# A change to a kernel

A Trainium2 kernel in Tile. Each change is traced through the code before it is run; then its result is given, and at the end why.

## The inputs

From the reference program:

~~~python
D_MODEL = 1024
BATCH = 1
SEQ = 2048
DEPTH = 1
CHUNK = 64
ATT_HEADS = 8
ATT_HEAD_DIM = 64
ATT_WIDTH = ATT_HEADS * ATT_HEAD_DIM
N_PREV_CHUNKS = 8
BAND_CHUNKS = N_PREV_CHUNKS + 1
REL_CLIP = 256
SSD_HEAD_DIM = 64
SSD_WIDTH = D_MODEL
SSD_HEADS = SSD_WIDTH // SSD_HEAD_DIM
SSD_GROUPS = 2
SSD_STATE = 128
SSD_CONV = 4
SSD_CHUNK = CHUNK
CONV_DIM = SSD_WIDTH + 2 * SSD_GROUPS * SSD_STATE
MIX_WIDTH = ATT_WIDTH + SSD_WIDTH
IN_PROJ = 3 * ATT_WIDTH + SSD_WIDTH + CONV_DIM + SSD_HEADS
SPLITS = [ATT_WIDTH, 2 * ATT_WIDTH, 3 * ATT_WIDTH,
          3 * ATT_WIDTH + SSD_WIDTH,
          3 * ATT_WIDTH + SSD_WIDTH + CONV_DIM]
D_FF = 4 * D_MODEL
EPS = 1e-5
kernel_name = "hymba_chunkattn_ssd_sqrelu_block"
_drawn_inputs = setup_inputs
def setup_inputs(seed: int = 0) -> dict:
    key = jax.random.key(seed)
    ks = jax.random.split(key, 16)
    f32 = jnp.float32
    x = jax.random.normal(ks[0], (BATCH, SEQ, D_MODEL), f32)
    norm_mix_w = 1.0 + 0.05 * jax.random.normal(ks[1], (DEPTH, D_MODEL), f32)
    w_in = jax.random.normal(ks[2], (DEPTH, D_MODEL, IN_PROJ), f32) * D_MODEL ** -0.5
    rel_bias = 0.1 * jax.random.normal(ks[3], (DEPTH, 2 * REL_CLIP + 1, ATT_HEADS), f32)
    conv_w = jax.random.normal(ks[4], (DEPTH, SSD_CONV, CONV_DIM), f32) * SSD_CONV ** -0.5
    conv_b = 0.01 * jax.random.normal(ks[5], (DEPTH, CONV_DIM), f32)
    dt0 = jnp.exp(jax.random.uniform(ks[6], (DEPTH, SSD_HEADS), f32,
                                     minval=np.log(1e-3), maxval=np.log(1e-1)))
    dt_bias = dt0 + jnp.log(-jnp.expm1(-dt0))
    a_log = jnp.log(jax.random.uniform(ks[7], (DEPTH, SSD_HEADS), f32, minval=1.0, maxval=16.0))
    d_skip = 1.0 + 0.1 * jax.random.normal(ks[8], (DEPTH, SSD_HEADS), f32)
    ssd_norm_w = 1.0 + 0.05 * jax.random.normal(ks[9], (DEPTH, SSD_WIDTH), f32)
    w_out = jax.random.normal(ks[10], (DEPTH, MIX_WIDTH, D_MODEL), f32) * MIX_WIDTH ** -0.5
    norm_mlp_w = 1.0 + 0.05 * jax.random.normal(ks[11], (DEPTH, D_MODEL), f32)
    w_ff1 = jax.random.normal(ks[12], (DEPTH, D_MODEL, D_FF), f32) * D_MODEL ** -0.5
    w_ff2 = jax.random.normal(ks[13], (DEPTH, D_FF, D_MODEL), f32) * D_FF ** -0.5
    norm_final_w = 1.0 + 0.05 * jax.random.normal(ks[14], (D_MODEL,), f32)
    return {"x": x, "norm_mix_w": norm_mix_w, "w_in": w_in, "rel_bias": rel_bias,
            "conv_w": conv_w, "conv_b": conv_b, "dt_bias": dt_bias, "a_log": a_log,
            "d_skip": d_skip, "ssd_norm_w": ssd_norm_w, "w_out": w_out,
            "norm_mlp_w": norm_mlp_w, "w_ff1": w_ff1, "w_ff2": w_ff2,
            "norm_final_w": norm_final_w}
def setup_inputs(seed=0):
    import zlib
    import numpy as np
    out = dict(_drawn_inputs(seed))
    spreads = {}
    factors = {'rel_bias': 8.0, 'conv_b': 5.615}
    for name, (base, spread) in spreads.items():
        noise = np.random.default_rng([zlib.crc32(name.encode()), seed]).standard_normal(out[name].shape)
        drawn = base * np.exp(spread * noise) if base else spread * noise
        out[name] = __import__('jax').numpy.asarray(drawn.astype(out[name].dtype))
    for name, factor in factors.items():
        out[name] = (out[name] * factor).astype(out[name].dtype)
    return out
~~~

## The kernel

This version passes the check below. Parts that the changes do not touch are left out, as marked.

~~~python
from contextlib import ExitStack
import concourse.bass as bass
import concourse.tile as tile
from concourse import mybir
from concourse.masks import make_identity
from concourse._compat import with_exitstack
F = mybir.dt.float32
R = mybir.dt.float32r
AF = mybir.ActivationFunctionType
ALU = mybir.AluOpType
PSUM = bass.MemoryType.PSUM
DRAM = bass.MemoryType.DRAM
TC = dict(schedule_with_timeline_sim=True)
P = 128
D = 1024
T = 2048
TH = 1024
NKT = D // P
HEADS = 8
FF = 4096
EPS = 1e-5
C_MIX, C_MLP, C_FIN, C_SSD, C_CW, C_CB, C_DS, C_AL, C_DTB = 0, 8, 16, 24, 32, 80, 92, 100, 116
NPAR = 120
FILL_0, FILL_1, FILL_A, FILL_Y = 3000, 4800, 880, 2100
FIRST = 2000
XB = 2
DT1, DT1B, DT2 = 32000, 10000, 5000
SSD0 = 13000
AHEAD, SKIP = 3, 2
HEAD = ((0, 512), (512, 1024))
W1, SQ = 7, 4
PA = {"P1": "A11", "P2": "A12", "P3": "S4", "P4": "A22", "P5": "S1", "P6": "S2", "P7": "S3"}
PB = {"P1": "B11", "P2": "B21", "P3": "B22", "P4": "T4", "P5": "T1", "P6": "T2", "P7": "T3"}
ON = {"P2": "P1", "P3": "P5", "P4": "P7"}
BLK = ("A21", "A22", "A11", "A12")
SUMS = {"B11": 0, "B22": 1, "T1": 2, "T3": 3, "B21": 4, "T2": 5, "T4": 6}
# ... lines 37 to 40 left out
FREED = (4, 5, 0, 2, 3, 1, 7, 6)
class Gemms:
    def __init__(self, load, split):
        self.load_, self.split_ = load, split
        self.units, self.at, self.gen = [], 0, None
        self.raw, self.w = {}, {}
        self.limit, self.due, self.held = None, 0, []
        self.horizon = 0
    def add(self, src, fn):
        self.units.append((src, fn))
    def load(self, i):
        if i < self.horizon and i not in self.raw and self.units[i][0] is not None:
            self.raw[i] = self.load_(self.units[i][0])
    def split(self, i):
        if i < self.horizon and i not in self.w and self.units[i][0] is not None:
            self.load(i)
            self.w[i] = self.split_(self.raw[i])
# ... lines 58 to 74 left out
    def fill(self, ns):
        self.due += ns
        while self.due > 0 and self.at < self.limit:
            self.due -= self.step() or 0
        self.due = min(self.due, 0)
    def finish(self, n):
        self.due = 0
        while self.at < n:
            self.step()
    def hold(self):
        while self.step() is not None:
            pass
        self.held.append(self.gen)
        self.gen = None
        self.at += 1
    def weave(self, n):
        for i in range(self.at, self.at + n):
            self.split(i)
        self.load(self.at + n)
        self.load(self.at + n + 1)
        gens = [self.units[i][1](*self.w.get(i, ())) for i in range(self.at, self.at + n)]
        yield
        left = list(gens)
        while left:
            left = [gen for gen in left if next(gen, None) is not None]
            yield
        for i in range(n):
            self.split(self.at + n + i)
        self.held += gens
        self.at += n
    def release(self, order=None):
        for i in order or range(len(self.held)):
            for _ in self.held[i]:
                pass
        self.held = []
@with_exitstack
def hymba(ctx, tc, xT, win, wdt, wout, w1, w2, par, rel, out):
    nc = tc.nc
    pe, act, dve, pool, sp = nc.tensor, nc.scalar, nc.vector, nc.gpsimd, nc.sync
    ctx.enter_context(tc.manual_schedule(engines={mybir.EngineType.PE}))
    def open_pool(name, side="left", space=None):
        es = ExitStack()
        kw = dict(name=name, bufs=1, reuse_waits="tile")
        if space is not None:
            kw["space"] = space
        else:
            kw["side"] = side
        return es, es.enter_context(tc.tile_pool(**kw))
    def bsl(b, n=512):
        return slice(b * n, (b + 1) * n)
    const = ctx.enter_context(tc.tile_pool(name="const", bufs=1, side="right"))
    wp = ctx.enter_context(tc.tile_pool(name="wp", bufs=1, side="right"))
    wq = ctx.enter_context(tc.tile_pool(name="wq", bufs=1, side="left"))
    dt_pool = ctx.enter_context(tc.tile_pool(name="dtp", bufs=1, side="right"))
    dram = ctx.enter_context(tc.tile_pool(name="dram", bufs=1, space=DRAM))
    def stream(src=None, shape=(P, TH), name="strm"):
        t = wp.tile(list(shape), F, name=name, tag="strm", bufs=2)
        if src is not None:
            sp.dma_start(t, src)
        return t
    ident = const.tile([P, P], F, name="ident")
    make_identity(nc, ident)
    ones = const.tile([P, P], F, name="ones")
    pool.memset(ones, 1.0)
    tri = const.tile([P, P], F, name="tri")
# ... lines 140 to 142 left out
    pr = const.tile([P, NPAR], F, name="pr")
    hcw = const.tile([P, 60], F, name="hcw")
    nmlp = const.tile([P, 8], F, name="nmlp")
    nega = const.tile([P, 16], F, name="nega")
    halo = const.tile([P, 12, 3], F, name="halo")
    pool.memset(halo, 0.0)
    state = [const.tile([P, 512], F, name=f"state{g}") for g in range(2)]
    def w_tile(name):
        return wq.tile([P, 8, P], R, name=name, tag="w", bufs=8)
    def parts(t):
        return t[:, 0], t[:, 1]
    h_d = dram.tile([2, NKT, P, TH], F, name="h_d")
    y_d = dram.tile([2, 8, P, TH], F, name="y_d")
    a_d = dram.tile([2, 4, P, TH], F, name="a_d")
    f_d = dram.tile([2, 4, 7, P, 4, 512], F, name="f_d")
    k_d = dram.tile([4, P, 2, 512], F, name="k_d")
    v_d = dram.tile([4, P, 4 * 256], F, name="v_d")
    cs_d = dram.tile([2, P, P], F, name="cs_d")
    def load_small():
        sp.dma_start(pr, par)
        act.activation(hcw, pr[:, C_CW:C_CW + 60], AF.Copy, scale=0.5)
        act.activation(nmlp, pr[:, C_MLP:C_MLP + 8], AF.Copy, scale=-1.0)
    def load_wd(s):
        wdtr = stream(wdt, (P, NKT, 16), "wdtr")
        wd = s.wd = dt_pool.tile([P, NKT, 48], R, name="wd")
        act.activation(wd[:, :, 0:16], wdtr, AF.Copy)
        act.activation(wd[:, :, 16:32], wdtr, AF.Copy, scale=0.0)
        dve.tensor_tensor(wd[:, :, 32:48], wdtr, wd[:, :, 0:16].bitcast(F), op=ALU.subtract)
    def split(hi, lo, raw):
        act.activation(hi, raw, AF.Copy)
        dve.tensor_tensor(lo, raw, hi.bitcast(F), op=ALU.subtract)
    def w_load(src):
        raw = wp.tile([P, 8, P], F, name="wraw", tag="wraw", bufs=2)
        sp.dma_start(raw, src)
        return raw
    def w_split(raw):
        hi, lo = w_tile("whi"), w_tile("wlo")
        split(hi, lo, raw)
        return hi, lo
    gm = Gemms(w_load, w_split)
    MM = 213
    def mm3(ps, terms, first=True, last=True, on=False):
        n = 3 * len(terms)
        i = 0
        for (wh, wl, xh, xl) in terms:
            for a, b in ((wh, xh), (wh, xl), (wl, xh)):
                pe.matmul(ps, a, b, start=(first and i == 0), stop=(last and i == n - 1),
                          skip_group_check=on)
                i += 1
            yield 3 * MM
    def rsqrt(v, r, t):
        act.activation(r, v, AF.Ln)
        act.activation(r, r, AF.Exp, scale=-0.5)
        act.activation(t, r, AF.Square)
        dve.tensor_tensor(t, t, v, op=ALU.mult)
        dve.tensor_scalar(t, t, -0.5, 1.5, op0=ALU.mult, op1=ALU.add)
        dve.tensor_tensor(r, r, t, op=ALU.mult)
    def split_scaled(src, w, hi, lo):
        act.activation(hi, src, AF.Copy, scale=w)
        dve.scalar_tensor_tensor(lo, src, w, hi.bitcast(F), op0=ALU.mult, op1=ALU.subtract)
    def split_loads(tile_, srcs):
        pairs = [parts(tile_()) for _ in srcs]
        for (_, lo), src in zip(pairs, srcs):
            sp.dma_start(lo.bitcast(F), src)
        def splits():
            for hi, lo in pairs:
                split(hi, lo, lo.bitcast(F))
                yield
        return pairs, splits()
    def x_tiles(s):
        return [s.xp.tile([P, 2, TH], R, name="x", tag="x", bufs=NKT) for _ in range(NKT)]
    def norm_rows(p_, ss, n, tp, q=None, scale=1.0 / D):
        sums = p_[:, 504:512] if p_.shape[1] == 512 else p_[:, 1016:1024]
        ss = ss if isinstance(ss, list) else [ss]
        for i, part in enumerate(ss):
            for t in range(n):
                pe.matmul(sums[:, t:t + 1], part[:, bsl(t, P)], ones[:, 0:1], start=(i == t == 0),
                          stop=(i == len(ss) - 1 and t == n - 1))
        v, r, t_, dg = tp(n)
        if q is None:
            dve.tensor_scalar(v, sums[:, 0:n], scale, EPS, op0=ALU.mult, op1=ALU.add)
        else:
            dve.tensor_tensor(v, sums[:, 0:n], q[0], op=ALU.mult)
            dve.tensor_scalar(v, v, scale, EPS, op0=ALU.mult, op1=ALU.add)
        act.activation(r, v, AF.Sqrt)
        dve.reciprocal(r, r)
        dve.tensor_tensor(t_, r, r, op=ALU.mult)
        dve.tensor_tensor(t_, t_, v, op=ALU.mult)
        dve.tensor_scalar(t_, t_, -0.5, 1.5, op0=ALU.mult, op1=ALU.add)
        if q is not None:
            dve.tensor_tensor(r, r, q[1], op=ALU.mult)
        dve.tensor_tensor(r, r, t_, op=ALU.mult)
        dve.tensor_tensor(dg, ident.unsqueeze(1).broadcast_to([P, n, P]),
                          r.unsqueeze(2).broadcast_to([P, n, P]), op=ALU.mult)
        yield
        dg = dg.rearrange("p a b -> p (a b)")
        for c in range(0, n * P, 512):
            w = min(512, n * P - c)
            pe.matmul(p_[:, c:c + w], ones, dg[:, c:c + w], start=True, stop=True)
        yield p_
    class H:
        pass
    hs = [H(), H()]
    def x_terms(s, wh, wl, c):
        return [(wh[:, kt, :], wl[:, kt, :], s.xh[kt][:, c], s.xl[kt][:, c]) for kt in range(NKT)]
    def cuts(s, ranges=((0, 512), (512, TH))):
        return [(c0 // 512, slice(c0 % 512, (c1 - 1) % 512 + 1), slice(c0, c1)) for c0, c1 in ranges]
    def in_proj(s, wh, wl, read, hold=None, ranges=((0, 512), (512, TH))):
        ps = {}
        wide = s.ps.tile([P, 2, 512], F, name="mw", tag="A", bufs=2) if hold == "A" else None
        for b, pc, c in cuts(s, ranges):
            if b not in ps:
                ps[b] = wide[:, b, :] if hold == "A" else s.ps.tile([P, 512], F, name="mm", tag="mm", bufs=2)
# ... lines 256 to 262 left out
    def u_dt(s):
        def fn():
            s.dtr = stream(None, (16, TH), "dtr")
            ps = {}
            for b, pc, c in cuts(s, s.head):
                if b not in ps:
                    ps[b] = s.ps.tile([P, 512], F, name="mm", tag="mm", bufs=2)
# ... lines 270 to 278 left out
    def u_conv(s, ci, keep):
        def fn(wh, wl):
            us = []
            def read(b, p_):
                if b == 0:
                    us.append(s.sa.tile([P, 1028], F, name="u", tag="u", bufs=2))
                    dve.tensor_copy(us[0][:, 0:3], halo[:, ci, :])
                act.activation(us[0][:, 3 + 512 * b:515 + 512 * b], p_, AF.Copy)
# ... lines 287 to 293 left out
            if ci < 8:
                o = s.sa.tile([P, TH], F, name="xs", tag="xs", bufs=8)
            else:
                o = s.sw.tile([P, TH], F, name="bc", tag="bc", bufs=4)
# ... lines 298 to 302 left out
            th = s.sa.tile([P, TH], F, name="th", tag="th", bufs=2)
# ... lines 304 to 307 left out
    def u_z(s, g, j):
        def fn(wh, wl):
            if g == 0:
                o = s.xs[0][j]
            elif j < 2:
                o = s.sw.tile([P, TH], F, name="sz", tag="bc", bufs=4)
            else:
                o = s.sa.tile([P, TH], F, name="sz", tag="xs", bufs=8)
            def read(b, p_):
                th = s.sw.tile([P, 512], F, name="zt", tag="yt", bufs=3)
                act.activation(th, p_, AF.Tanh, scale=0.5)
                y = o[:, bsl(b)]
                if g:
                    dve.scalar_tensor_tensor(y, th, 1.0, p_, op0=ALU.add, op1=ALU.mult)
                else:
                    dve.scalar_tensor_tensor(y, p_, 0.5, y, op0=ALU.mult, op1=ALU.mult)
                    dve.scalar_tensor_tensor(y, th, 1.0, y, op0=ALU.add, op1=ALU.mult)
# ... lines 325 to 329 left out
    def squares(s, g):
        xs = s.xs[g]
        s.yacc = s.sa.tile([P, 1028], F, name="yacc", tag="u", bufs=2)[:, :TH]
        act.activation(s.yacc, xs[0], AF.Square)
        for j in range(1, 4):
            sq = s.sa.tile([P, TH], F, name="ysq", tag="th", bufs=2)
            act.activation(sq, xs[j], AF.Square)
            dve.tensor_tensor(s.yacc, s.yacc, sq, op=ALU.add)
    def group_norm(s, g):
        xs = s.xs[g]
        r = s.sa.tile([P, 1028], F, name="yr", tag="u", bufs=2)[:, :TH]
        v = s.sw.tile([P, TH], F, name="rv", tag="rn", bufs=1)
        for b in range(2):
            p_ = s.ps.tile([P, 512], F, name="sB", tag="B", bufs=2)
            pe.matmul(p_, ones, s.yacc[:, bsl(b)], start=True, stop=True)
            dve.tensor_scalar(v[:, bsl(b)], p_, 1.0 / 512, EPS, op0=ALU.mult, op1=ALU.add)
        t = s.sa.tile([P, TH], F, name="rt", tag="th", bufs=2)
# ... lines 347 to 351 left out
    def u_group_norm(s, g):
        def fn():
            group_norm(s, g)
            yield 1800
        return fn
    def u_q(s, p):
        def fn(wh, wl):
            def read(b, p_):
                if b == 0:
                    s.qh[p] = [s.aw.tile([P, TH], R, name="qhh", tag="q", bufs=6) for _ in range(2)]
                    s.ql[p] = [s.aw.tile([P, TH], R, name="qll", tag="q", bufs=6) for _ in range(2)]
                for hd in range(2):
                    sl = slice(64 * hd, 64 * hd + 64)
                    hh, ll = s.qh[p][hd], s.ql[p][hd]
                    for o in range(2):
                        act.activation(hh[64 * o:64 * o + 64, bsl(b)], p_[sl, :], AF.Copy, scale=-0.125)
                    for o in range(2):
                        dve.scalar_tensor_tensor(ll[64 * o:64 * o + 64, bsl(b)], p_[sl, :], -0.125,
                                                 hh[sl, bsl(b)].bitcast(F), op0=ALU.mult, op1=ALU.subtract)
            yield from in_proj(s, wh, wl, read, "A" if p == 0 else None)
        return fn
    def u_k(s, p):
        def fn(wh, wl):
            def read(b, p_):
                if b == 0:
                    s.ks[p] = [s.kp.tile([P, 1536], R, name="ks", tag="ks", bufs=3) for _ in range(2)]
# ... lines 378 to 391 left out
    def u_v(s, p):
        def fn(wh, wl):
            vfs = []
            def read(b, p_):
                vf = s.al.tile([P, 512], F, name="vf", tag="vf", bufs=2)
                act.activation(vf, p_, AF.Copy)
                vfs.append(vf)
            yield from in_proj(s, wh, wl, read, "A" if p == 0 else None)
            vt = s.vt[p] = s.aw.tile([P, 12, 2, 2, 64], R, name="vt", tag="vt", bufs=2)
# ... lines 401 to 403 left out
            for b in range(2):
                vp = s.ps.tile([P, 512], F, name="sB", tag="B", bufs=2)
# ... lines 406 to 415 left out
    def u_wo_y(s, d):
        def fn(wh, wl):
            hx = stream(xT[d * P:(d + 1) * P, s.t0:s.t0 + TH])
            def terms(b, js):
                return [(wh[:, i, :], wl[:, i, :], s.ym[i][0][:, bsl(b)], s.ym[i][1][:, bsl(b)]) for i in js]
            ps = [s.ps.tile([P, 512], F, name="mm", tag="mm", bufs=2) for _ in range(2)]
# ... lines 422 to 434 left out
    def u_wo_a(s, dd):
        def fn(wh, wl):
            hs_, X = [], {n: (s.X[n][0][:, dd, :], s.X[n][1][:, dd, :]) for n in s.X}
            def tmp(name):
                return s.mp.tile([P, 512], F, name=name, tag="xt", bufs=5)
            def parts_of(n, src, w):
                split_scaled(src, w, *X[n])
            for z in range(2):
# ... lines 443 to 445 left out
                else:
                    hx = s.vp.tile([P, TH], F, name="hx", tag="h", bufs=2)
                    sp.dma_start(hx, h_d[s.hf, d])
                p_ = s.ps.tile([P, 2, 512], F, name="mf", tag="M", bufs=4)
# ... lines 450 to 479 left out
    def sum_a(n, o, v):
        a, b, op = {"S1": ("A21", "A22", ALU.add), "S2": ("S1", "A11", ALU.subtract),
                    "S3": ("A21", "A11", ALU.subtract), "S4": ("A12", "S2", ALU.subtract)}[n]
        o = {"S1": o, "S2": v.get("S1"), "S3": v.get("A21"), "S4": v.get("S2")}[n]
        dve.tensor_tensor(o, v[a], v[b], op=op)
        v[n] = o
    class Step1:
        def __init__(self, s, mp):
            self.s, self.mp, self.t, self.v = s, mp, {}, {}
        def load(self, i):
            raw = w_load(w1[self.mp, i]).rearrange("p (a b) c -> p a (b c)", a=2)
            self.v.update(zip((("A21", "A11"), ("A22", "A12"))[i], parts(raw)))
        def tile(self, n):
            self.t[n] = w_tile("w1").rearrange("p (a b) c -> p a (b c)", a=2)
        def split(self, n):
            if n[0] == "S":
                sum_a(n, self.s.vp.tile([P, 512], F, name="s1", tag="s1", bufs=1) if n == "S1" else None, self.v)
            if n not in self.t:
                self.tile(n)
            split(*parts(self.t[n]), self.v[n])
        def step(self, k):
            if k == 1:
                self.tile("S2")
            else:
                for n in {0: ("A11",), 2: ("S1", "S2"), 3: ("S3",), 4: ("A12",), 5: ("S4",), 6: ("A22",)}[k]:
                    self.split(n)
    def ff1(s, w, nw):
        for mp in range(16):
            nnw = Step1(s, mp + 2) if mp < 14 else None
            bank = {}
            def product(p, js):
                b = bank.get(ON.get(p, p))
                new = b is None
                if new:
                    b = bank[p] = s.ps.tile([P, 512], F, name="fb", tag="F", bufs=8)
                (wh, wl), (xh, xl) = parts(w.t[PA[p]]), s.X[PB[p]]
                for _ in mm3(b, [(wh[:, bsl(j, P)], wl[:, bsl(j, P)], xh[:, j, :], xl[:, j, :]) for j in js],
                             p not in ON and js[0] == 0, js[-1] == 3, p in ON):
                    pass
# ... lines 519 to 521 left out
            st = s.fw.tile([P, 8, 512], F, name="st", tag="st", bufs=2)
            a11, a22, t1, t3, a21, t2, t4, a12 = (st[:, i, :] for i in range(8))
            u = s.fw.tile([P, 512], F, name="u", tag="u", bufs=2)
            def square(o, x):
                act.activation(o, x, AF.Relu)
                act.activation(o, o, AF.Square)
# ... lines 528 to 558 left out
    def ff2(s):
        vs, ws, aa = [{} for _ in range(4)], {}, {}
        order = [(c, p) for c in range(4) for p in (ORD2F, ORD2, ORD2, ORD2L)[c]]
        def tile_w(c, n):
            i = (4 * c + BLK.index(n)) % 5
            vs[c][n] = s.f2.tile([P, 4, 512], F, name="w2", **(dict(tag="rb", bufs=2) if i < 2 else
                                                             dict(tag="ra", bufs=3)))
        def load_w(c, n, dps=slice(0, 4)):
            sp.dma_start(vs[c][n][:, dps, :], w2[c, BLK.index(n)][:, dps, :])
        def tile_s(c):
            vs[c]["S1"] = s.f2.tile([P, 4, 512], F, name="ws", tag="ws", bufs=1)
        def tile_wl(q):
            ws[q] = ([w_tile("w2h").rearrange("p (a b) c -> p a (b c)", a=2) for _ in range(2)],
                     s.f2.tile([P, 4, 512], R, name="wl", tag="wl", bufs=2))
# ... lines 573 to 586 left out
        def tile_a(q):
            aa[q] = [None, s.f2.tile([P, 4, 512], R, name="al", tag="al", bufs=3)]
        def load_a(q, js=slice(0, 4)):
            if q < len(order):
                c, p = order[q]
                if q:
                    tile_a(q)
                sp.dma_start(aa[q][1][:, js, :].bitcast(F), f_d[s.hf, c, SUMS[PB[p]]][:, js, :])
        def split_a(q):
            if q < len(order):
                if q:
                    aa[q][0] = s.f2.tile([P, 4, 512], R, name="ah", tag="ah", bufs=2)
                for js in (slice(0, 4),) if q else (slice(0, 2), slice(2, 4)):
                    hi, lo = (t[:, js, :] for t in aa[q])
                    split(hi, lo, lo.bitcast(F))
        def bank_of(c, p):
            if c == 0:
                return "N" if p == "P5" else "M"
            return "MN"[(c + ("P6", "P7" if c < 3 else "P1").count(p)) % 2]
        for n in ("A11", "A12", "A21", "A22"):
            tile_w(0, n)
        vs[0]["S1"] = s.f2.tile([P, 4, 512], F, name="ws", tag="ws", bufs=1)
        tile_a(0)
        aa[0][0] = s.f2.tile([P, 4, 512], R, name="ah", tag="ah", bufs=2)
# ... lines 611 to 620 left out
        load_w(0, "A22")
        bank = {}
        for q, (c, p) in enumerate(order):
            k = q % 7
# ... lines 625 to 628 left out
            if c < 3:
                for n in ({0: BLK[:1], 5: BLK[1:2], 6: BLK[2:]} if c == 0 else
                          {0: BLK[:1], 3: BLK[1:2], 5: BLK[2:]}).get(k, ()):
                    tile_w(c + 1, n)
                    load_w(c + 1, n)
            ah, al = aa[q]
            for g in range(2):
                if p not in ON:
                    bank[p, g] = s.ps.tile([P, 2, 512], F, name="mf", tag=bank_of(c, p), bufs=2)
                b = bank[ON.get(p, p), g]
                wh, wl = ws[q][0][g], ws[q][1][:, 2 * g:2 * g + 2, :]
                for js in (range(4),) if q else (range(2), range(2, 4)):
                    for z in range(2):
                        for _ in mm3(b[:, z, :], [(wh[:, z, bsl(j, P)], wl[:, z, bsl(j, P)], ah[:, j, :], al[:, j, :])
                                                  for j in js], p not in ON and js[0] == 0, js[-1] == 3, p in ON):
                            pass
                dps = slice(2 * g, 2 * g + 2)
                if p in ("P1", "P6"):
                    o = s.accu[:, dps, :]
                else:
                    m, n = {"P2": (0, 0), "P3": (0, 1), "P4": (1, 0), "P5": (1, 1), "P7": (1, 1)}[p]
                    o = s.acc[:, dps, m, n, :]
                if c == 0 and p not in ("P6", "P7"):
                    act.activation(o, b, AF.Copy)
                else:
                    dve.tensor_tensor(o, b, o, op=ALU.add)
                if c == 3 and p in ("P7", "P2", "P4"):
                    last_squares(s, g, m, n)
            if c == 3 and p == "P1":
                for m, n in ((1, 1), (0, 1), (1, 0)):
                    o = s.acc[:, :, m, n, :]
                    dve.tensor_tensor(o, o, s.accu, op=ALU.add)
                for g in range(2):
                    last_squares(s, g, 0, 1)
    def last_squares(s, g, m, n):
        if (n, m, g) not in s.osum:
            s.osum.append((n, m, g))
        first = len([x for x in s.osum if x[0] == n]) == 1
        o = s.acc[:, 2 * g:2 * g + 2, m, n, :]
        if first:
            act.activation(s.osq[n], o, AF.Square)
        else:
            sq = stream(None, (P, 2, 512), "osq")
            act.activation(sq, o, AF.Square)
            dve.tensor_tensor(s.osq[n], s.osq[n], sq, op=ALU.add)
    marks = {}
    def mark(hf, name):
        marks[hf, name] = len(gm.units)
    for hf in range(2):
        s = hs[hf]
        s.hf, s.t0 = hf, hf * TH
# ... lines 680 to 707 left out
    def until(s, name):
        gm.finish(marks[s.hf, name])
    def dt_chain(s):
        def sm(tag, name):
            return dt_pool.tile([P, P], F, name=name, tag=tag, bufs=1)
        dtp = s.ps.tile([P, 512], F, name="sB", tag="B", bufs=2)
        for c in range(8):
            pe.transpose(dtp[:, c * 16:(c + 1) * 16], s.dtr[:, c * P:(c + 1) * P], ident[:16, :16])
        u_ = sm("d0", "dt_u")
        dve.tensor_copy(u_, dtp[:, :P])
        e_ = sm("d1", "dt_e")
        act.activation(e_, u_, AF.Abs)
        act.activation(e_, e_, AF.Exp, scale=-1.0)
        s_ = sm("d2", "dt_s")
        dve.tensor_scalar(s_, e_, 2.0, None, op0=ALU.add)
        dve.reciprocal(s_, s_)
        dve.tensor_tensor(s_, s_, e_, op=ALU.mult)
        s2 = sm("d3", "dt_s2")
        dve.tensor_tensor(s2, s_, s_, op=ALU.mult)
        dve.tensor_scalar(e_, s2, 2.0 / 17.0, 2.0 / 15.0, op0=ALU.mult, op1=ALU.add)
        for n in (13, 11, 9, 7, 5, 3, 1):
            dve.tensor_tensor(e_, e_, s2, op=ALU.mult)
            dve.tensor_scalar(e_, e_, 2.0 / n, None, op0=ALU.add)
        dve.tensor_tensor(e_, e_, s_, op=ALU.mult)
        s.dtt = sm("d4", "dtt")
        dve.scalar_tensor_tensor(s.dtt, u_, 0.0, e_, op0=ALU.max, op1=ALU.add)
        if s.hf == 0:
            tc.keep_in_program_order(act.activation(nega, pr[:, C_AL:C_AL + 16], AF.Exp))
            act.activation(nega, nega, AF.Copy, scale=-1.0)
        da = sm("d3", "at")
        dve.tensor_tensor(da.rearrange("p (c h) -> p c h", h=16), s.dtt.rearrange("p (c h) -> p c h", h=16),
                          nega.unsqueeze(1).broadcast_to([P, 8, 16]), op=ALU.mult)
        yield
        csp = s.ps.tile([P, 512], F, name="sB", tag="B", bufs=2)
        pe.matmul(csp[:, 0:P], tri, da, start=True, stop=True)
        pe.matmul(csp[:, P:2 * P], ones, da, start=True, stop=True)
        s.cst = sm("d0", "cst")
        dve.tensor_copy(s.cst, csp[:, 0:P])
        s.etot = sm("d1", "etot")
        act.activation(s.etot, csp[:, P:2 * P], AF.Exp)
        s.dec = sm("d2", "dec")
        dve.tensor_tensor(s.dec, csp[:, P:2 * P], s.cst, op=ALU.subtract)
        act.activation(s.dec, s.dec, AF.Exp)
        yield
        csT = s.ps.tile([P, 512], F, name="sB", tag="B", bufs=2)
        pe.transpose(csT[:, 0:P], s.cst, ident)
        csr = sm("d3", "csr")
        dve.tensor_copy(csr, csT[:, 0:P])
        sp.dma_start(cs_d[s.hf], csr)
        yield
    def ssd_a(s, g, c):
        r = H()
        sw, hf = s.sw, s.hf
# ... lines 761 to 763 left out
        E = r.E = sw.tile([P, 8, P], F, name="csb", tag="csb", bufs=3)
        sp.dma_start(E, cs_d[hf, col, :].partition_broadcast(P))
        r.ecs = sw.tile([P, 4, P], F, name="ecs", tag="ecs", bufs=2)
        src = cs_d[hf, col, :].rearrange("(j two) l -> two j l", two=2)
# ... lines 768 to 773 left out
        tp = s.ps.tile([P, 512], F, name="sB", tag="B", bufs=2)
        for j in range(4):
            pe.transpose(tp[:, bsl(j, P)], xs[j][:, ch], ident)
        r.X = sw.tile([P, 8, 64], F, name="X", tag="X", bufs=2)
        dve.tensor_tensor(r.X, tp.rearrange("p (h d) -> p h d", d=64),
                          s.dtt[:, col].unsqueeze(2).broadcast_to([P, 8, 64]), op=ALU.mult)
        sB = s.ps.tile([P, 512], F, name="sB", tag="B", bufs=2)
        pe.transpose(sB[:, 0:P], Bf[:, ch], ident)
        pe.matmul(sB[:, P:2 * P], Bf[:, ch], Cf[:, ch], start=True, stop=True)
        cbm = sw.tile([P, P], F, name="cbm", tag="cbm", bufs=2)
        dve.tensor_tensor(cbm, sB[:, P:2 * P], tri, op=ALU.mult)
        r.Bt = sw.tile([P, P], F, name="Bt", tag="Bt", bufs=2)
# ... lines 786 to 788 left out
        r.Xd = sw.tile([P, 8, 64], F, name="Xd", tag="Xd", bufs=2)
        dve.tensor_tensor(r.Xd, r.X, s.dec[:, col].unsqueeze(2).broadcast_to([P, 8, 64]), op=ALU.mult)
        return r
    def ssd_b(s, g, c, r):
# ... lines 793 to 796 left out
        yp = s.ps.tile([P, 2, 512], F, name="yp", tag="A", bufs=2)
        yd = yp[:, 0, :].rearrange("p (j l) -> p j l", l=P)
        yo = yp[:, 1, :].rearrange("p (j l) -> p j l", l=P)
        t = s.sw.tile([P, 4, P], F, name="yt", tag="yt", bufs=3)
# ... lines 801 to 811 left out
        if not last:
            st = s.ps.tile([P, 512], F, name="sB", tag="B", bufs=2)
# ... lines 814 to 824 left out
    def ssd(s, g, fill):
        gm.fill(SSD0)
        r = ssd_a(s, g, 0)
        gm.fill(fill)
        for c in range(8):
            n = ssd_a(s, g, c + 1) if c < 7 else None
            gm.fill(fill)
            ssd_b(s, g, c, r)
            gm.fill(fill)
            r = n
    def att_s(s, p, hd, qg, i):
        if qg == 0 and i == 0:
            head = 2 * p + hd
            s.bias = s.al.tile([P, 640], F, name="bias", tag="bias", bufs=2)
# ... lines 839 to 846 left out
        S = s.ps.tile([P, 2, 512], F, name="S", tag="A", bufs=2)
# ... lines 848 to 851 left out
        pt = s.al.tile([P, 640], F, name="pt", tag="pt", bufs=2)
        mx = s.al.tile([P, 1], F, name="mx", tag="mx", bufs=4)
        sm = s.al.tile([P, 1], F, name="sum", tag="sum", bufs=4)
# ... lines 855 to 864 left out
    def att_t(s, i, r):
        pt, nk = r
        if i == 0:
            s.ph = s.kp.tile([P, 4, 5, P], R, name="ph", tag="ph", bufs=1)
            s.pl = s.kp.tile([P, 4, 5, P], R, name="pl", tag="pl", bufs=1)
        n = nk * P
        tp = s.ps.tile([P, 2, 512], F, name="tp", tag="A", bufs=2).rearrange("p a b -> p (a b)")
# ... lines 872 to 877 left out
    def att_v(s, p, hd, qg):
        pv = s.ps.tile([P, 512], F, name="sB", tag="B", bufs=2)
        order = [kb for kb in (4, 3, 5, 2, 6, 1, 7, 0) if kb >= (4 if s.hf == 0 and qg == 0 else 0)]
        z = 0
        for kb in order:
            i0, i1 = max(0, kb - 4), min(3, kb)
            lhsT = s.vt[p][:, 4 * qg + kb, hd, :, :].rearrange("p a d -> p (a d)")
            b0 = i0 * 4 + kb
            for t_ in (s.ph, s.pl):
                rhs = t_.rearrange("p i c k -> p (i c) k")[:, b0:b0 + 4 * (i1 - i0) + 1:4, :]
                pe.matmul(pv[:, i0 * P:(i1 + 1) * P], lhsT, rhs, start=(z == 0), stop=(z == 2 * len(order) - 1))
                z += 1
        vs = s.al.tile([64, 512], F, name="vs", tag="vf", bufs=2)
        act.activation(vs, pv[64:128, :], AF.Copy)
        dve.tensor_tensor(vs, pv[0:64, :], vs, op=ALU.add)
        sp.dma_start(a_d[s.hf, p, 64 * hd:64 * hd + 64, bsl(qg)], vs)
    def open_y(s):
        gm.limit = marks[s.hf, "woy"]
        s.ytiles = x_tiles(s)
        s.ym, s.ysplit = split_loads(lambda: s.ytiles.pop(0), [y_d[s.hf, i] for i in range(8)])
        for _ in range(AHEAD):
            next(s.ysplit)
    def attention(s):
# ... lines 901 to 903 left out
        def fill(ns):
            if s.skip:
                s.skip -= 1
                return
            gm.fill(ns)
            if gm.at >= marks[s.hf, "p3"] and s.ym is None:
                open_y(s)
                s.skip = SKIP
        s.ym, s.skip = None, 0
        for n, b in enumerate(blocks):
            nr = None
            if n + 1 < len(blocks):
                if blocks[n + 1][0] != b[0]:
                    until(s, f"p{b[0] + 1}")
# ... lines 918 to 930 left out
    def last_rows(s, n, p_):
        def tp(n):
            t = [s.fw.tile([P, n], F, name="tn", tag="tn", bufs=6) for _ in range(3)]
            return *t, s.fw.tile([P, n, P], F, name="dg", tag="dg", bufs=2)
        rows = norm_rows(p_, [s.osq[n][:, z, :] for z in range(2)], 4, tp,
                         (s.rc[:, 0, 4 * n:4 * n + 4], s.rc[:, 1, 4 * n:4 * n + 4]))
        yield next(rows)
        r = next(rows)[:, 0:512]
        for d in range(NKT):
            o = s.acc[:, d // 2, d % 2, n, :]
            dve.scalar_tensor_tensor(o, o, pr[:, C_FIN + d:C_FIN + d + 1], r, op0=ALU.mult, op1=ALU.mult)
            sp.dma_start(out[d * P:(d + 1) * P, s.t0 + 512 * n:s.t0 + 512 * n + 512], o)
            yield
    def mixer(s):
        s.es_s1, s.sa = open_pool(f"ssda{s.hf}", "left")
        s.es_s2, s.sw = open_pool(f"ssdb{s.hf}", "right")
        gm.limit = marks[s.hf, "m0"]
        gm.release()
        if s.hf == 0:
            gm.fill(DT1)
        else:
            gm.fill(DT1B)
        for _ in s.chain:
            gm.fill(DT2)
        until(s, "m0")
        gm.limit = marks[s.hf, "m1"]
        ssd(s, 0, FILL_0)
        until(s, "m1")
        gm.limit = marks[s.hf, "z"]
        ssd(s, 1, FILL_1)
        until(s, "z")
        for j in range(4):
            o = s.xs[1][j]
            dve.scalar_tensor_tensor(o, s.sz[4 + j], 0.5, o, op0=ALU.mult, op1=ALU.mult)
        squares(s, 1)
        gm.hold()
        group_norm(s, 1)
        gm.hold()
        gm.hold()
        s.es_s2.close()
        s.es_s1.close()
        s.es_a2, s.kp = open_pool(f"attb{s.hf}", "left")
        s.es_a1, s.al = open_pool(f"atta{s.hf}", "right")
        s.es_a3, s.aw = open_pool(f"attc{s.hf}", "right")
        gm.limit = marks[s.hf, "p3"]
        gm.release((1, 2, 0))
        gm.fill(FIRST)
        attention(s)
        s.es_a3.close()
        s.es_a1.close()
        s.es_a2.close()
        s.es_v, s.vp = open_pool(f"vp{s.hf}", "right")
        s.es_m, s.mp = open_pool(f"am{s.hf}", "right")
        s.am, asplit = split_loads(lambda: s.mp.tile([P, 2, TH], R, name="am", tag="am", bufs=4),
                                   [a_d[s.hf, i] for i in range(4)])
        for _ in asplit:
            pass
        until(s, "woy")
        s.es_ps.close()
        s.es_x.close()
    def means(p_, v):
        for b in range(2):
            dve.tensor_scalar(v[:, bsl(b)], p_[b], 1.0 / D, EPS, op0=ALU.mult, op1=ALU.add)
    def sums_f(s, src):
        p_ = [s.ps.tile([P, 512], F, name="fb", tag="F", bufs=8) for _ in range(2)]
        for b in range(2):
            pe.matmul(p_[b], ones, src[:, bsl(b)], start=True, stop=True)
        return p_
    def mlp(s):
        s.es_ps, s.ps = open_pool(f"psW{s.hf}", space=PSUM)
        s.es_xx, xx = open_pool(f"xx{s.hf}", "left")
        s.X = {}
        for p in ORD1:
            n = PB[p]
            s.X[n] = tuple(xx.tile([P, 4, 512], R, name=f"x{n}{i}") for i in "hl")
# ... lines 1006 to 1018 left out
        s.es_ps, s.ps = open_pool(f"psF{s.hf}", space=PSUM)
        s.es_f, s.fw = open_pool(f"ff{s.hf}", "right")
        ra = s.fw.tile([P, TH], F, name="ra")
        n = hs[1]
        def squares_of(src, kt):
            hx = stream(src)
            act.activation(hx if kt else ra, hx, AF.Square)
            if kt:
                dve.tensor_tensor(ra, ra, hx, op=ALU.add)
        for mp in ff1(s, w, nw):
# ... lines 1029 to 1031 left out
            elif mp == 6:
                s.v = s.vp.tile([P, TH], F, name="v", tag="h", bufs=2)
# ... lines 1034 to 1036 left out
            elif mp == 7:
                p_ = s.ps.tile([P, 512], F, name="fb", tag="F", bufs=8)
                for t in range(8):
                    pe.matmul(p_[:, t:t + 1], ra[:, bsl(t, P)], ident[:, 0:1], start=True, stop=True)
                s.rc = const.tile([P, 2, 8], F, name="rc")
                dve.tensor_copy(s.rc[:, 1, :], p_[:, 0:8])
                dve.tensor_tensor(s.rc[:, 0, :], s.rc[:, 1, :], s.rc[:, 1, :], op=ALU.mult)
            elif s.hf == 0 and 8 <= mp < 12:
                for kt in (2 * mp - 16, 2 * mp - 15):
                    squares_of(xT[kt * P:(kt + 1) * P, TH:2 * TH], kt)
            elif s.hf == 0 and mp == 13:
                s.rx = s.vp.tile([P, TH], F, name="rx", tag="h", bufs=2)
                rv = stream(None, name="rv")
                means(sums_f(s, ra), rv)
                rsqrt(rv, s.rx, ra)
            elif mp == 15:
                s.es_xx.close()
                s.es_g, s.f2 = open_pool(f"f2{s.hf}", "left")
                products = ff2(s)
                next(products)
        s.es_f.close()
        s.es_ps.close()
        s.es_ps, s.ps = open_pool(f"psG{s.hf}", space=PSUM)
        s.es_f, s.fw = open_pool(f"fg{s.hf}", "right")
        s.acc = s.fw.tile([P, 4, 2, 2, 512], F, name="acc")
        s.accu = s.fw.tile([P, 4, 512], F, name="accu")
        s.osq = [s.accu[:, 2 * n:2 * n + 2, :] for n in range(2)]
        s.osum = []
        tail = lambda: s.ps.tile([P, 2, 512], F, name="mf", tag="M", bufs=2).rearrange("p a b -> p (a b)")
        for c, k, p in products:
            if s.hf == 0 and (c, k) == (2, 2):
                load_wd(n)
            if s.hf == 0 and (c, k) == (3, 6):
                gm.horizon = len(gm.units)
                gm.split(gm.at + 1)
            if c == 1 or (c, k) == (2, 0):
                d = 7 * (c - 1) + k
                hx = stream(h_d[s.hf, d])
                dve.tensor_tensor(hx, hx, s.v, op=ALU.mult)
                o = s.acc[:, d // 2, d % 2].rearrange("p a b -> p (a b)")
                dve.tensor_tensor(o, o, hx, op=ALU.add)
        if s.hf == 0:
            s.es_g.close()
            s.es_ps.close()
            n.es_x, n.xp = open_pool("xp1", "left")
            n.es_ps, n.ps = open_pool("psA1", space=PSUM)
            xt = x_tiles(n)
            n.xh, n.xl = zip(*(parts(xt[i]) for i in FREED))
            for kt in range(NKT):
                src = xT[kt * P:(kt + 1) * P, TH:2 * TH]
                xr = w_load(src.rearrange("p (a b) -> p a b", b=P)).rearrange("p a b -> p (a b)") if kt % 2 else stream(src)
                dve.tensor_tensor(xr, xr, s.rx, op=ALU.mult)
                split_scaled(xr, pr[:, C_MIX + kt:C_MIX + kt + 1], n.xh[kt], n.xl[kt])
            rows = [last_rows(s, b, n.ps.tile([P, 512], F, name="sB", tag="B", bufs=2)) for b in (1, 0)]
            products = gm.weave(3)
            for _ in range(NKT + 1):
                next(products)
            for r in rows:
                next(r)
            for _ in products:
                pass
            for r in rows:
                for _ in r:
                    pass
            n.chain = dt_chain(n)
            next(n.chain)
            s.es_f.close()
            s.es_v.close()
        else:
            for b in (1, 0):
                for _ in last_rows(s, b, tail()):
                    pass
            s.es_f.close()
            s.es_v.close()
            s.es_g.close()
            s.es_ps.close()
    s = hs[0]
    gm.horizon = marks[0, "woa"]
    s.es_x, s.xp = open_pool("xp0", "left")
    s.xh, s.xl = zip(*(parts(t) for t in x_tiles(s)))
    s.es_ps, s.ps = open_pool("psA0", space=PSUM)
    es_n, nw = open_pool("norm0", "right")
    xr = [nw.tile([P, TH], F, name=f"xr{kt}") for kt in range(NKT)]
    warm = nw.tile([P, 1], F, name="warm")
    act.activation(warm, ones[:, 0:1], AF.Sqrt)
    def x_load(c):
        for kt in range(NKT):
            sp.dma_start(xr[kt][:, c], xT[kt * P:(kt + 1) * P, c])
    def x_squares(c):
        w = c.stop - c.start
        ss = nw.tile([P, 512], F, name="ss", tag="ss", bufs=2)[:, :w]
        for kt in range(NKT):
            sq = nw.tile([P, 512], F, name="sq", tag="sq", bufs=SQ)[:, :w] if kt else ss
            act.activation(sq, xr[kt][:, c], AF.Square)
            if kt:
                add = dve.tensor_tensor(ss, ss, sq, op=ALU.add)
                if c.start:
                    tc.keep_in_program_order(add)
                yield ss
    def x_norm(c, ss, following, found):
        w = c.stop - c.start
        def tp(n):
            t = [nw.tile([P, n], F, name="tn", tag="tn", bufs=6) for _ in range(3)]
            return *t, nw.tile([P, n, P], F, name="dg", tag="dg", bufs=1)
        rows = norm_rows(s.ps.tile([P, 512], F, name="sB", tag="B", bufs=2), ss, w // P, tp)
        yield next(rows)
        r = next(rows)[:, :w]
        for kt in range(NKT):
            xb = nw.tile([P, 512], F, name="xb", tag="xb", bufs=XB)[:, :w]
# ... lines 1146 to 1167 left out
        for _ in range(W1 if i + 1 < len(cols) else NKT):
            next(products)
    for _ in products:
        pass
    es_n.close()
    s.chain = dt_chain(s)
# ... lines 1174 to 1177 left out
def _layout(inp):
# ... lines 1179 to 1210 left out
    a["rel"] = c(np.tile(rel[idx].T, (1, 129)))
    return a
_INS = ["xT", "win", "wdt", "wout", "w1", "w2", "par", "rel"]
def kernel(**inputs):
# ... lines 1215 to 1220 left out
    for n in _INS:
        arrays[f"in_{n}"] = a[n]
        args.append(nc.dram_tensor(f"in_{n}", a[n].shape, mybir.dt.from_np(a[n].dtype), kind="ExternalInput").ap())
    args.append(nc.dram_tensor("out_0", (D, T), F, kind="ExternalOutput").ap())
# ... lines 1225 to 1229 left out
~~~

## The check

Each version is built for the chip and then run in the instruction-level simulator with its race detector on. The run must end, and the outputs must be finite and agree with the reference within bounds. A version can fail by a data race, a semaphore race, a deadlock, NaN or inf, wrong values, a read of memory that it has not written, or a refusal by the build. The simulator fills memory that was never written with NaN and refuses most reads of bytes that still belong to an earlier tile. Tile gives a tile its slot at its first write; tiles of one tag take their slots in the order in which the code first writes them, while other ready work may be reordered; a deadlock over slots is found when the kernel is built.

## Change 1, to the kernel above

~~~diff
--- before.py
+++ after.py
@@ -154,6 +154,7 @@
     h_d = dram.tile([2, NKT, P, TH], F, name="h_d")
     y_d = dram.tile([2, 8, P, TH], F, name="y_d")
     a_d = dram.tile([2, 4, P, TH], F, name="a_d")
+    x_d = dram.tile([NKT, P, TH], F, name="x_d")
     f_d = dram.tile([2, 4, 7, P, 4, 512], F, name="f_d")
     k_d = dram.tile([4, P, 2, 512], F, name="k_d")
     v_d = dram.tile([4, P, 4 * 256], F, name="v_d")
@@ -632,16 +633,39 @@
                     tile_w(c + 1, n)
                     load_w(c + 1, n)
             ah, al = aa[q]
-            for g in range(2):
-                if p not in ON:
-                    bank[p, g] = s.ps.tile([P, 2, 512], F, name="mf", tag=bank_of(c, p), bufs=2)
+            def product(g, js, c=slice(0, 512)):
+                if p not in ON and js[0] == 0 and c.start == 0:
+                    bank[p, g] = s.ps.tile([P, 2, 512], F, name="mf", tag=bank_of(*order[q]), bufs=2)
                 b = bank[ON.get(p, p), g]
                 wh, wl = ws[q][0][g], ws[q][1][:, 2 * g:2 * g + 2, :]
+                for z in range(2):
+                    for _ in mm3(b[:, z, c], [(wh[:, z, bsl(j, P)], wl[:, z, bsl(j, P)], ah[:, j, c], al[:, j, c])
+                                              for j in js], p not in ON and js[0] == 0, js[-1] == 3, p in ON):
+                        pass
+                return b
+            if q == len(order) - 1:
+                if s.hf == 0:
+                    banks = [product(g, range(4)) for g in range(2)]
+                    yield 3, 7, p
+                    for g in range(2):
+                        o = s.acc[:, 2 * g:2 * g + 2, 1, 0, :]
+                        dve.tensor_tensor(o, banks[g], o, op=ALU.add)
+                        last_squares(s, g, 1, 0)
+                else:
+                    s.sq = [stream(None, (P, 2, 512), "osq") for _ in range(2)]
+                    for h in range(2):
+                        cs = bsl(h, 256)
+                        for g in range(2):
+                            b = product(g, range(4), cs)
+                            for z in range(2):
+                                o = s.acc[:, 2 * g + z, 1, 0, cs]
+                                dve.tensor_tensor(o, b[:, z, cs], o, op=ALU.add)
+                                act.activation(s.sq[g][:, z, cs], o, AF.Square)
+                            yield 3, 7 + h, g
+                return
+            for g in range(2):
                 for js in (range(4),) if q else (range(2), range(2, 4)):
-                    for z in range(2):
-                        for _ in mm3(b[:, z, :], [(wh[:, z, bsl(j, P)], wl[:, z, bsl(j, P)], ah[:, j, :], al[:, j, :])
-                                                  for j in js], p not in ON and js[0] == 0, js[-1] == 3, p in ON):
-                            pass
+                    b = product(g, js)
                 dps = slice(2 * g, 2 * g + 2)
                 if p in ("P1", "P6"):
                     o = s.accu[:, dps, :]
@@ -652,7 +676,7 @@
                     act.activation(o, b, AF.Copy)
                 else:
                     dve.tensor_tensor(o, b, o, op=ALU.add)
-                if c == 3 and p in ("P7", "P2", "P4"):
+                if c == 3 and p in ("P7", "P2"):
                     last_squares(s, g, m, n)
             if c == 3 and p == "P1":
                 for m, n in ((1, 1), (0, 1), (1, 0)):
@@ -928,18 +952,29 @@
             r = nr
         gm.fill(2000)
         att_v(s, *group)
-    def last_rows(s, n, p_):
+    def last_rows(s, n, p_, h=None):
+        nt, t0 = (4, 0) if h is None else (2, 2 * h)
+        cs = slice(t0 * P, (t0 + nt) * P)
         def tp(n):
-            t = [s.fw.tile([P, n], F, name="tn", tag="tn", bufs=6) for _ in range(3)]
-            return *t, s.fw.tile([P, n, P], F, name="dg", tag="dg", bufs=2)
-        rows = norm_rows(p_, [s.osq[n][:, z, :] for z in range(2)], 4, tp,
-                         (s.rc[:, 0, 4 * n:4 * n + 4], s.rc[:, 1, 4 * n:4 * n + 4]))
+            t = [s.fw.tile([P, 4], F, name="tn", tag="tn", bufs=6)[:, :n] for _ in range(3)]
+            return *t, s.fw.tile([P, 4, P], F, name="dg", tag="dg", bufs=2)[:, :n]
+        squares = [s.osq[n][:, z, cs] for z in range(2)]
+        if h is not None:
+            squares += [t[:, z, cs] for t in s.sq for z in range(2)]
+        rows = norm_rows(p_, squares, nt, tp,
+                         tuple(s.rc[:, i, 4 * n + t0:4 * n + t0 + nt] for i in range(2)))
         yield next(rows)
-        r = next(rows)[:, 0:512]
+        r = next(rows)[:, 0:nt * P]
+        if s.hf == 0:
+            act.activation(s.accu[:, 2 * n, :], r, AF.Copy)
+            r = s.accu[:, 2 * n, :]
+        yield
         for d in range(NKT):
-            o = s.acc[:, d // 2, d % 2, n, :]
-            dve.scalar_tensor_tensor(o, o, pr[:, C_FIN + d:C_FIN + d + 1], r, op0=ALU.mult, op1=ALU.mult)
-            sp.dma_start(out[d * P:(d + 1) * P, s.t0 + 512 * n:s.t0 + 512 * n + 512], o)
+            o = s.acc[:, d // 2, d % 2, n, cs]
+            op = dve.scalar_tensor_tensor(o, o, pr[:, C_FIN + d:C_FIN + d + 1], r, op0=ALU.mult, op1=ALU.mult)
+            if s.hf == 0:
+                tc.keep_in_program_order(op)
+            sp.dma_start(out[d * P:(d + 1) * P, s.t0 + 512 * n + cs.start:s.t0 + 512 * n + cs.stop], o)
             yield
     def mixer(s):
         s.es_s1, s.sa = open_pool(f"ssda{s.hf}", "left")
@@ -1063,12 +1098,41 @@
         s.osq = [s.accu[:, 2 * n:2 * n + 2, :] for n in range(2)]
         s.osum = []
         tail = lambda: s.ps.tile([P, 2, 512], F, name="mf", tag="M", bufs=2).rearrange("p a b -> p (a b)")
+        rows = []
         for c, k, p in products:
+            if s.hf == 0 and c == 0 and k > 2:
+                for kt in (2 * k - 6, 2 * k - 5):
+                    hx = stream(xT[kt * P:(kt + 1) * P, TH:2 * TH])
+                    dve.scalar_tensor_tensor(hx, hx, pr[:, C_MIX + kt:C_MIX + kt + 1], s.rx,
+                                             op0=ALU.mult, op1=ALU.mult)
+                    sp.dma_start(x_d[kt], hx)
             if s.hf == 0 and (c, k) == (2, 2):
                 load_wd(n)
+            if s.hf == 0 and (c, k) == (3, 4):
+                gm.horizon = len(gm.units)
+                gm.load(gm.at + 1)
+                gm.load(gm.at + 2)
             if s.hf == 0 and (c, k) == (3, 6):
-                gm.horizon = len(gm.units)
                 gm.split(gm.at + 1)
+                gm.split(gm.at + 2)
+            if s.hf == 0 and k == 7:
+                s.es_g.close()
+                n.es_x, n.xp = open_pool("xp1", "left")
+                xt = x_tiles(n)
+                n.xh, n.xl = zip(*(parts(xt[i]) for i in FREED))
+                for hi, lo, src in zip(n.xh, n.xl, (x_d[kt] for kt in range(NKT))):
+                    sp.dma_start(lo.bitcast(F), src)
+                for hi, lo in zip(n.xh, n.xl):
+                    split(hi, lo, lo.bitcast(F))
+            if s.hf == 1 and (c, k) == (3, 6):
+                rows.append(last_rows(s, 1, tail()))
+                next(rows[0])
+            if s.hf == 1 and (c, k, p) == (3, 7, 0):
+                for _ in rows[0]:
+                    pass
+            if s.hf == 1 and (c, k, p) == (3, 8, 0):
+                rows.append(last_rows(s, 0, tail(), 0))
+                next(rows[1])
             if c == 1 or (c, k) == (2, 0):
                 d = 7 * (c - 1) + k
                 hx = stream(h_d[s.hf, d])
@@ -1076,17 +1140,8 @@
                 o = s.acc[:, d // 2, d % 2].rearrange("p a b -> p (a b)")
                 dve.tensor_tensor(o, o, hx, op=ALU.add)
         if s.hf == 0:
-            s.es_g.close()
             s.es_ps.close()
-            n.es_x, n.xp = open_pool("xp1", "left")
             n.es_ps, n.ps = open_pool("psA1", space=PSUM)
-            xt = x_tiles(n)
-            n.xh, n.xl = zip(*(parts(xt[i]) for i in FREED))
-            for kt in range(NKT):
-                src = xT[kt * P:(kt + 1) * P, TH:2 * TH]
-                xr = w_load(src.rearrange("p (a b) -> p a b", b=P)).rearrange("p a b -> p (a b)") if kt % 2 else stream(src)
-                dve.tensor_tensor(xr, xr, s.rx, op=ALU.mult)
-                split_scaled(xr, pr[:, C_MIX + kt:C_MIX + kt + 1], n.xh[kt], n.xl[kt])
             rows = [last_rows(s, b, n.ps.tile([P, 512], F, name="sB", tag="B", bufs=2)) for b in (1, 0)]
             products = gm.weave(3)
             for _ in range(NKT + 1):
@@ -1096,15 +1151,20 @@
             for _ in products:
                 pass
             for r in rows:
+                next(r)
+            n.chain = dt_chain(n)
+            next(n.chain)
+            for r in rows:
                 for _ in r:
                     pass
-            n.chain = dt_chain(n)
-            next(n.chain)
             s.es_f.close()
             s.es_v.close()
         else:
-            for b in (1, 0):
-                for _ in last_rows(s, b, tail()):
+            rows.append(last_rows(s, 0, tail(), 1))
+            for r in rows[1:]:
+                next(r)
+            for r in rows[1:]:
+                for _ in r:
                     pass
             s.es_f.close()
             s.es_v.close()
~~~

### Trace

1. Hunks in order.
 - New DRAM tile `x_d`, [8,128,1024].
 - ff2: an inner `product(g, js, c)`. The last `q` gets its own branch: hf 0 yields `3, 7, p` between matmuls and evacuation; hf 1 works in two 256-column halves with `s.sq` (tag "strm").
 - `last_squares` no longer follows P4 in the common path.
 - `last_rows`: optional half `h`, an `accu` copy of the row for hf 0, an extra yield, kept order on DVE.
 - mlp: x_d written at c == 0, earlier weight loads and splits, x tiles filled at k == 7, the hf 1 tail spread over yields, dt_chain moved ahead of the output scaling.

2. Name shadowing. In `product`, `c` is a column slice. Does `bank_of` get the slice? No: `bank_of(*order[q])` takes (c, p) from the list. `q`, `p`, `ah`, `al` are closed over, but every call happens inside the same trip, and the yields suspend that trip rather than advance it. For q=0, the calls are js=range(2) and then range(2,4): js[0]==0 makes the bank once, and the second finds it.

3. Matmul order at q=0. Before: js outer, z inner, starting only with js[0]==0. After: the same loop through `product`. Start and stop flags are identical. The returned `b` is the last call's bank for that g, which is right.

4. Last trip, q=27. The branch writes acc[...,1,0], which is P4's target in the table `"P4": (1, 0)`. ORD2L is left out; P4 as its last entry cannot be read directly. Evidence: old tails ran n=1 before n=0; P2 is on P1 and P4 is on P7; osq aliases accu, so P1 must be spent before P7's squares. P4 last fits all of these, and the new code hard-codes it.

5. Bank for q=27. P4 is in ON, so `product` makes no tile and uses bank["P7", g]. For c=3, `bank_of` gives index (3+0)%2=1, "N", for P7 and (3+1)%2=0, "M", for P1. P4 accumulates with start False on P7's bits, in both the 512 and 256-column forms. The Trainium skill's PSUM page says a matmul without `first_mm` adds where the bit is set; P7 set all 512 columns of each z bank, and no start follows in those banks.

6. Could hf 1 collide on a bank? DVE reads `b[:, z, 0:256]` while PE later writes columns 256:512 of the same bank. Both are accesses to one tile, and Tile serializes same-bank accesses of two engines within a tensor. h=0,g=0 DVE reads therefore precede h=1,g=0 matmuls.

7. Squares in hf 1. n=0 needs m=0 (P2, in osq[0]) and m=1 (P4, in s.sq). P2 g=0 writes osq[0]; g=1 adds. s.sq[g][:, z, cs] covers g 0,1 and z 0,1, so all four m=1 blocks. `last_rows` with h adds four parts: osq z 0,1 restricted to cs, and wants also `for t in s.sq for z in range(2)`, four more, six in all. Each d is counted once. n=1 has h None: osq[1] holds P1's (m=0) and P7's (m=1), complete before P4's trip. Values agree.

8. Are the halves written before being read? Yields run (3,7,0), (3,7,1), (3,8,0), (3,8,1). rows[1] (half 0) starts at (3,8,0), after both g of h=0. rows[2] (half 1) starts after the loop. rows[0] starts at (3,6). The ordinary yield lies in left-out lines before `if c < 3`; it precedes q=27's matmuls, since the new branch has its own yields.

9. PSUM tag "M", two slots, in hf 1. P1's two tiles end with P2's evacuation. tail #1 (rows[0]) at (3,6), tail #2 at (3,8,0), tail #3 after the loop. #3 waits for a slot of #1, whose readers were all traced at (3,7,0). No cycle. "tn" bufs 6: 3+3, then 3 reuse rows[0]'s. "dg" bufs 2: the third reuses rows[0]'s, whose broadcast matmul precedes on PE.

10. Half shapes. nt=2: tiles are [P,4][:, :2] and dg [P,4,P][:, :2], contiguous, so `p (a b)` gives 256. sums sits at columns 1016:1024 of the second bank; the broadcast writes p_[:, 0:256] of the first. rc slice 4*0+2*h, width 2. The start flag only at i=t=0 clears the bits, and the other column overwrites. After the loop, rows[1] advances to its second yield while rows[2] reaches its first; both then drain.

11. Stream slots in hf 1. `s.sq` takes both "strm" slots; no later `stream` call remains in hf 1. P7's and P2's square streams have all their readers traced earlier. Closed.

12. x_d. k = 3..6 gives kt 0,1 / 2,3 / 4,5 / 6,7: all eight. The value is x·w·rx, formerly (x·rx)·w, so equal up to rounding. rx is first written at mp 13, before ff2's loop, and the old code read it later still, so its "h" slot is live. At k == 7 the DMA reads x_d after the stores by Tile's tracking of DRAM tiles.

13. Early x tiles. At k == 7, hf 0, `es_g.close()` follows all q=27 matmuls in PE order; after the yield only banks, acc, accu and streams are touched, none in f2. The left stack has f2 on top, so xp1 opens in its place. `split(hi, lo, lo.bitcast(F))` is the same in-place form as `split_loads`, with lo written by DMA first. PSUM banks stay open until `es_ps.close()` after the loop.

14. Weight slots. At (3,4) two "wraw" loads fill both slots; ff1's raws are past. At (3,6) splits take four "w" tiles; q=26 and q=27 hold four: eight in total, and q=24,25 matmuls are already traced. weave then finds both splits present, and loads at+3, at+4 wait only for those splits. `split_w` is partly left out, but even a q=27 tile placed after would wait only on earlier products.

15. dt_chain before the output. It needs an "sB" slot, bufs 2, held by the two rows. Second `next(r)` issues the broadcast and `act.activation(s.accu[:, 2 * n, :], r, AF.Copy)`, the last PSUM read; later scaling reads accu. So the slot frees without the delayed outputs. The copy overwrites osq[n]'s plane after its sums matmuls: a tracked WAR. Slices 2 and 0 do not overlap between rows.

16. Kept order on DVE. `keep_in_program_order(op)` puts the scalings in traced order, after dt_chain's first part. That part needs dtr, PE transposes and `nega`, all traced earlier, and the "sB" slot of step 15; nothing before waits on the scalings. Operands are SBUF for hf 0, one PSUM input for hf 1: legal.

17. Weighing. No fault found. The riskiest access is hf 1's half-column P4 product sharing a bank with DVE reads, closed by Tile's same-tensor bank ordering; next is the sB slot, closed by the accu copy. Residual doubt lies in the left-out yields and ORD2L. The forecast is a pass. One correction to step 7: the part count is two from osq plus four from s.sq, six.

Verdict before the run: it passes the check (chance of passing: 84 in 100).

### Result

The version passed the check.

## Why change 1 passed

A near version deadlocked:

~~~text
DeadlockException: Deadlock detected!
Tile wraw_10250 (needed by I-10251, InstDMACopy from kernel.py::177) is waiting for a slot of tag 'wraw' (without tag= or offset=, a tile's tag is its name) of pool 'wp' (bufs=2); all of that tag's slots are held by wraw_10008, wraw_10010.
Tile w2_8688 (needed by I-8689, InstDMACopy from kernel.py::568) is waiting for a slot of tag 'rb' of pool 'f20' (bufs=2); all of that tag's slots are held by w2_8294, w2_8295.
Tile strm_8954 (needed by I-8955, InstDMACopy from kernel.py::133) is waiting for a slot of tag 'strm' (without tag= or offset=, a tile's tag is its name) of pool 'wp' (bufs=2); all of that tag's slots are held by strm_8818, strm_8887.
[cut]
~~~

From that version to this one:

~~~diff
--- before.py
+++ after.py
@@ -635,5 +635,5 @@
             ah, al = aa[q]
             def product(g, js, c=slice(0, 512)):
-                if p not in ON and (p, g) not in bank:
+                if p not in ON and js[0] == 0 and c.start == 0:
                     bank[p, g] = s.ps.tile([P, 2, 512], F, name="mf", tag=bank_of(*order[q]), bufs=2)
                 b = bank[ON.get(p, p), g]
@@ -966,4 +966,7 @@
         yield next(rows)
         r = next(rows)[:, 0:nt * P]
+        if s.hf == 0:
+            act.activation(s.accu[:, 2 * n, :], r, AF.Copy)
+            r = s.accu[:, 2 * n, :]
         yield
         for d in range(NKT):
~~~

The place that could most easily break is the PSUM slot choice in `product`. `bank = {}` is made once before the loop over 28 entries of `order`, and its keys are `(p, g)`, so a key from c=0 is still present at c=1, 2 and 3. The line `if p not in ON and js[0] == 0 and c.start == 0:` makes a fresh tile on each trip whose `p` is not in `ON`, and at q=0 the second `js` range finds the tile of the first.

The near version tested `(p, g) not in bank`. The c=0 tiles are then used again by c=1 to 3 and cannot be released. At c=0 `bank_of` sends P1, P6 and P7 to tag "M": six tiles for two slots. The second of those products can get no slot until later trips have run, and PE is under `manual_schedule`, so those trips stand behind it.

The message fits. `w2_8688` waits for "rb", which at c=0 holds two tiles, A21 and A22 (indices 0 and 1). So it is likely the c=1 block A22, (4+1)%5=0, asked for at k=5 of c=0. The `strm` and `wraw` waits are likely downstream. The printed part names no PSUM tag; the message is cut. The deciding rule comes from the code (`bufs=2`, the persistent dict) and the message's slot wording. The repair has a second part, the hf 0 copy of the row into `accu`, which lets the "sB" slots go before `dt_chain` asks for one. That place is traced after all of `ff2` for hf 0, so it does not explain a wait inside pool `f20`; whether its absence alone would have stopped the build is not shown.

On a chip. No chip run of this version is shown, and a pass in the simulator leaves that open.

The trace in hindsight. The forecast was right. One printed count is false: in step 7 the "four parts" from `osq` are two. Step 2 decided most: it saw that `product` makes the bank once at q=0 and that `bank_of(*order[q])` gets the true entry. It did not ask whether keys left from an earlier c would suppress a new tile, which is what the near version did. Step 7's loose "adds four parts" was recounted in step 17 as two plus four, six. Steps 4, 8 and 14 leaned on left-out lines (`ORD2L`, the ordinary yield, `split_w`). The pass settles the doubts of steps 4 and 8 in the simulator; the tag "w" slots of step 14 and the tag "M" slots of step 9 it settles at the build, where a deadlock over slots is found.

To carry over. When a loop body moves into a helper that decides whether to allocate a PSUM tile, check whether the dict it consults outlives the trip: a key kept from an earlier trip, if it suppresses the new tile so that the old one is used again, prolongs that tile's life and can exhaust a tag's slots.
